# A change to a kernel

A Trainium2 kernel in raw Bass. Each change is traced through the code before it is run; then its result is given, and at the end why.

## The inputs

From the reference program:

~~~python
D_MODEL = 1024
BATCH = 1
SEQ = 512
DEPTH = 1
MIX_WIDTH = D_MODEL
ATTN_WIDTH = MIX_WIDTH // 2
SSM_WIDTH = MIX_WIDTH - ATTN_WIDTH
HEAD_DIM = 64
N_HEADS = ATTN_WIDTH // HEAD_DIM
DILATED_BRANCHES = ((128, 1), (512, 4), (2048, 16))
BLOCK = 128
SSM_GROUP = 16
N_SSM_GROUPS = SSM_WIDTH // SSM_GROUP
STATE_DIM = 64
D_FF = 2816
IN_WIDTH = 3 * ATTN_WIDTH + SSM_WIDTH
NORM_EPS = 1e-6
DT_MIN = 1e-3
DT_MAX = 1e-1
DEPTH_2 = 2
D_MIX = D_MODEL
D_POOL = D_MIX // 2
D_HGRN = D_MIX - D_POOL
POOL_WINDOWS = (2, 4, 8, 16)
N_POOL_GROUPS = len(POOL_WINDOWS)
POOL_GROUP_DIM = D_POOL // N_POOL_GROUPS
HGRN_HEADS = 4
HGRN_HEAD_DIM = D_HGRN // HGRN_HEADS
CHUNK = 64
D_IN = D_POOL + 4 * D_HGRN
D_FF_2 = ((8 * D_MODEL // 3 + 127) // 128) * 128
ALPHA = (2.0 * DEPTH_2) ** 0.25
BETA = (8.0 * DEPTH_2) ** -0.25
LN_EPS = 1e-5
RMS_EPS = 1e-6
_drawn_inputs = setup_inputs
def setup_inputs(seed=0):
    out = dict(first_inputs(seed))
    for name, value in second_inputs(seed + 1).items():
        if name != "x":
            out[name + "_2"] = value
    return out
def setup_inputs(seed=0):
    import zlib
    import numpy as np
    out = dict(_drawn_inputs(seed))
    spreads = {}
    factors = {'a_re': 64.0,
     'b_glu': 8.0,
     'ffn2_post_g': 3.235,
     'pool_scale_2': 8.0,
     'hgrn_norm_g_2': 24.543,
     'b_re': 2.845,
     'b_im': 2.882,
     'c_re': 2.846,
     'c_im': 2.725}
    for name, (base, spread) in spreads.items():
        noise = np.random.default_rng([zlib.crc32(name.encode()), seed]).standard_normal(out[name].shape)
        drawn = base * np.exp(spread * noise) if base else spread * noise
        out[name] = __import__('jax').numpy.asarray(drawn.astype(out[name].dtype))
    for name, factor in factors.items():
        out[name] = (out[name] * factor).astype(out[name].dtype)
    return out
~~~

## The kernel

This version passes the check below. Parts that the changes do not touch are left out, as marked.

~~~python
import math
import concourse.bass as bass
from concourse import mybir
P = 128
T = 512
D = 1024
KD = D // P
NF = 2816 // P
F32 = mybir.dt.float32
F32R = mybir.dt.float32r
U8 = mybir.dt.uint8
ALU = mybir.AluOpType
ACT = mybir.ActivationFunctionType
AX_X = mybir.AxisListType.X
MUL, ADD, SUB = ALU.mult, ALU.add, ALU.subtract
# ... lines 16 to 18 left out
EARLY = 2
# ... lines 20 to 48 left out
def stream_plan():
# ... lines 50 to 58 left out
    def rows(name, nk, nn):
# ... lines 60 to 82 left out
    def then_inc(self, *a):
        return self
# ... lines 85 to 100 left out
    def done(self, name, *keys, empties=()):
        n = self.count[name] = self.count.get(name, 0) + 1
        if self.counting:
            for key in keys:
                assert key not in self.value, key
                self.value[key] = (name, n)
            for use in empties:
                self.emptied.setdefault(use, []).append((name, n))
        return self.sem(name), 1
    def at(self, key):
        if self.counting:
            return None, 0
        name, n = self.value[key]
        return self.sem(name), n
# ... lines 115 to 124 left out
        self.before = {}
        self.held = set()
        self.turn = 0
    def take(self, use, hold=False):
        if use in self.of:
# ... lines 130 to 139 left out
def build(nc, x_d, w_d, cst_d, s5_d, att_d, msk_d, out_d):
    n_units = w_d.shape[0]
    S = Steps(nc)
    B = Banks()
    top = [1152]
    def at(name, shape, dt, offset=None):
        size = math.prod(shape[1:]) * (1 if dt == U8 else 4)
        if offset is None:
            offset = top[0]
            top[0] += (size + 31) // 32 * 32
        return nc.alloc_sbuf_tensor_at(name, list(shape), dt, offset=offset)
    X = at("X", [P, KD, T], F32)
# ... lines 152 to 167 left out
    Rb = at("Rb", [P, T], F32)
    MUb = at("MUb", [P, T], F32)
# ... lines 170 to 173 left out
    sq = at("sq", [P, T], F32)
# ... lines 175 to 191 left out
    Y, _ = ar("Y", [P, KD, T], F32)
# ... lines 193 to 209 left out
    FS, _ = ar("FS", [P, 64, 2, 16], F32, o_wr)
    XS, _ = ar("XS", [P, 64, 2, 16], F32, o_wr + 8192)
# ... lines 212 to 220 left out
    FT, _ = ar("FT", [P, 4, T], F32)
    TT, _ = ar("TT", [P, 4 * T], F32)
# ... lines 223 to 227 left out
    PA, _ = ar("PA", [P, 2, 16 + T], F32)
# ... lines 229 to 231 left out
    def bank(use):
        return bank_t[B.of.get(use, 0)]
    def c(name, i=None, n=1):
        a, b = COLS[name]
        return cst[:, a:b] if i is None else cst[:, a + i:a + i + n]
# ... lines 237 to 245 left out
    NEXT = {"f1": "m1", "m1": "f2", "f2": "a0", "a0": "h0", "h0": "b0", "b0": "a1", "a1": "h1", "h1": "b1"}
    def tensor_program(pe):
        pos = [0]
        def tile(n=1):
# ... lines 250 to 253 left out
            ends = (("unit", u),) if t + n == 8 else ()
            h = u % NS
            return whi[:, h, t * P:(t + n) * P], wlo[:, h, t * P:(t + n) * P], ends
        def open_bank(use, hold=False):
# ... lines 258 to 268 left out
        def gemm_group(use, fresh, keys=(), mid=None, idle=0):
# ... lines 270 to 273 left out
            for i in range(4):
                hi, lo, ends = tiles[i] = tile()
# ... lines 276 to 283 left out
            for i in range(4):
                hi, lo, ends = tiles[i]
# ... lines 286 to 288 left out
            for k in range(1, KD):
# ... lines 290 to 292 left out
                for i in range(4):
                    hi, lo, ends = tile()
                    last = k == KD - 1
# ... lines 296 to 301 left out
        def gemm_tokens(use, toks, fresh, mid, idle=0):
# ... lines 303 to 305 left out
            for k in range(KD):
                hi, lo, ends = tile(4)
                last = k == KD - 1
# ... lines 309 to 323 left out
        def row(use, nk, mh, ml, hk, lk, fresh, keys=(), mid=None):
            b = open_bank(use, True)
            for k in range(nk):
                hi, lo, ends = tile()
# ... lines 328 to 335 left out
        def half_rows(st, hk, lk):
            for nb in range(4):
                b = open_bank((st, "row", nb), True)
                for k in range(4):
                    hi, lo, ends = tile()
# ... lines 341 to 344 left out
        def rest_rows(st, hk, lk, mid=None):
            for nb in range(4):
                b = bank((st, "row", nb))
                for k in range(4, 8):
                    hi, lo, ends = tile()
# ... lines 350 to 373 left out
        def spread(slot, use, made, idle=0):
# ... lines 375 to 382 left out
        def rms_cols(tag, perm=False):
            b = open_bank((tag, "cols"))
            for name, src in (("acc", acc), ("sq", sq)):
                pe.wait_ge(*S.at((name, tag)))
                for p_ in range(2 if perm else 1):
                    last = name == "sq" and p_ == (1 if perm else 0)
                    col_sums(src[:, :], b, name == "acc" and not p_, (("full", (tag, "cols")),) if last else (), p_ == 1)
        def rms_mid(st, perm=False):
# ... lines 391 to 411 left out
        def ffn_out_rows(st, mid=None):
# ... lines 413 to 416 left out
        def out_ln(st, nk, rows):
            for nb in rows(ln_mid(st, nk)):
                if nb == 3:
                    for k in range(4):
                        bank_squares(st, k)
                elif nb > 3:
                    bank_squares(st, nb)
            keep_on(open_bank((st, "mean")), 4)
            pe.wait_ge(*S.at(("Y", st, 7)))
            col_sums(Y[:, 7, :], bank((st, "sum z")), False, (("full", (st, "sum z")),))
            pe.wait_ge(*S.at(("sq", st)))
            col_sums(sq[:, :], bank((st, "sum zz")), False, (("full", (st, "sum zz")),))
            spread(1, (st, "mean"), ("spread", (st, "mean")))
            spread(0, (st, "scale"), ("spread", (st, "scale")), 3)
            B.let_go((st, "sum z"))
            B.let_go((st, "sum zz"))
# ... lines 433 to 578 left out
        def mixer_2(st):
            def level(li):
                for h in range(4):
                    use = (st, "level", li, h)
                    b = open_bank(use)
                    if h == 0:
                        pe.wait_ge(*S.at(("QP", st, li)))
                        pe.wait_ge(*S.at(("KS", st, li)))
# ... lines 587 to 650 left out
            for g in range(4):
                b = open_bank((st, "pool", g))
                hi, lo, ends = tile()
# ... lines 654 to 679 left out
    def scalar_program(act):
# ... lines 681 to 684 left out
        def hi(u):
            next_hi[0] = u + 1
            act.wait_ge(landed[u % NS], 16 * (u // NS + 1))
            act.activation(whi[:, u % NS, :], wraw[:, u % NS, :], ACT.Copy).then_inc(*S.done("weights_hi", ("hi", u)))
        def table(func):
            act.activation(epsc[:, 3:4], epsc[:, 0:1], func)
        def split_hi(st, k, src, scale=1.0):
            act.activation(Hh[:, k, :], src, ACT.Copy, scale=scale).then_inc(*S.done("moving_hi", ("Hh", st, k)))
        def pre_norm(st, g, k, free):
# ... lines 694 to 696 left out
            if k == 0:
                if free:
                    act.wait_ge(*S.at(("full", ((free, "post"), "cols"))))
                act.activation(acc[:, :], X[:, k, :], ACT.Square).then_inc(*S.done("squares", ("acc 0", st)))
            if k == KD - 1:
                act.activation(sq[:, :], X[:, k, :], ACT.Square).then_inc(*S.done("squares", ("sq", st)))
# ... lines 703 to 706 left out
        def rms_mid(st, k, n=4):
# ... lines 708 to 711 left out
            if k == KD - 1:
                if st == "m1":
                    act.wait_ge(*S.at(("gate", "f1", NF - 1)))
# ... lines 715 to 717 left out
                act.activation(Rb[:, :], bank((st, "rms"))[:, :], ACT.Copy).then_inc(
                    *S.done("scales", ("Rb", st), empties=[(st, "rms")]))
        def scale_x(st):
            for k in range(KD):
                act.wait_ge(*S.at(("Hl", st, k)))
                act.activation(X[:, k, :], X[:, k, :], ACT.Copy, scale=ALPHA).then_inc(
                    *S.done("scales", ("X scaled", st, k)))
        def ffn(st, rms, arena_free, side=None, tmp_free=()):
            for j in range(0, NF, 2):
# ... lines 727 to 752 left out
                for i in range(2):
                    act.wait_ge(*S.at(("product", st, j + i)))
                    act.activation(Ah[:, j + i, :], tmp[2 + i][:, :], ACT.Copy).then_inc(
# ... lines 756 to 763 left out
        def out_rms(st, nk, ends, y_free, before):
            for nb in range(KD):
                hi_to(ends[nb] - 1)
                row = bank((st, "row", nb))[:, :]
                act.wait_ge(*S.at(("full", (st, "row", nb))))
                if nb == KD - 1:
                    table(ACT.Sqrt)
                    act.wait_ge(*S.at(("full", (before, "cols"))))
                    act.activation(sq[:, :], row, ACT.Square).then_inc(*S.done("squares", ("sq", (st, "post"))))
                if nb == 0:
                    for key in y_free:
                        act.wait_ge(*S.at(key))
                act.activation(Y[:, nb, :], row, ACT.Copy).then_inc(
                    *S.done("rows_out", ("Y", st, nb), empties=[(st, "row", nb)]))
                if nb < KD - 1:
                    act.wait_ge(*S.at(("Y", st, nb)))
                if nb == 0:
                    act.wait_ge(*S.at(("full", (before, "cols"))))
                    act.activation(acc[:, :], Y[:, nb, :], ACT.Square).then_inc(
                        *S.done("squares", ("acc 0", (st, "post"))))
                elif nb < KD - 1:
                    square(st, nb, Y[:, nb, :])
        def post_norm(st, then, g, small_free):
            act.wait_ge(*S.at(small_free))
            rms_root((st, "post"), 4)
            hi_to(START[then])
            for k in range(KD):
                act.wait_ge(*S.at(("x", st, k)))
                if g:
                    pre_norm(then, g, k, st)
                else:
                    if k == 0:
                        act.wait_ge(*S.at(("H free", st)))
                    split_hi(then, k, X[:, k, :])
        def out_ln(st, nk, ends, then, li, acc_free, used):
            for nb in range(KD):
                if nb == 3:
                    hi_to(ends[nb] - nk + nk // 2 + 1)
                    act.wait_ge(*S.at(("full", (st, "mu"))))
                    if used:
                        act.wait_ge(*S.at(used))
                    act.activation(MUb[:, :], bank((st, "mu"))[:, :], ACT.Copy).then_inc(
                        *S.done("scales", ("mu", st), empties=[(st, "mu")]))
                hi_to(ends[nb] - 1)
                if nb == KD - 1:
                    table(ACT.Sqrt)
                if nb == 3:
                    act.wait_ge(*S.at(("Y centred", st, 0)))
                    act.wait_ge(*S.at(acc_free))
                    act.activation(acc[:, :], Y[:, 0, :], ACT.Square).then_inc(*S.done("squares", ("acc 0", st)))
                    for k in range(1, 4):
                        act.wait_ge(*S.at(("Y centred", st, k)))
                        square(st, k, Y[:, k, :])
                elif nb > 3:
                    act.wait_ge(*S.at(("Y", st, nb)))
                    if nb < KD - 1:
                        square(st, nb, Y[:, nb, :])
                    else:
                        act.activation(sq[:, :], Y[:, nb, :], ACT.Square).then_inc(*S.done("squares", ("sq", st)))
# ... lines 823 to 832 stand in the diff
                    act.activation(Hh[:, k, :], Y[:, k, :], ACT.Identity, scale=lg, bias=lb_).then_inc(
                        *S.done("moving_hi", ("Hh", then, k)))
                act.activation(X[:, k, :], Y[:, k, :], ACT.Identity, scale=lg, bias=lb_).then_inc(
                    *S.done("rows_out", ("X", st, k)))
        def s5_small():
            yield
            def S_(i):
                return sp5[:, i, :]
            act.activation(S_(0), c("log_dt"), ACT.Exp).then_inc(*S.done("s5_act", "dt"))
            yield
            act.wait_ge(*S.at("dt a"))
            act.activation(S_(3), S_(1), ACT.Exp).then_inc(*S.done("s5_act", "magnitude"))
# ... lines 845 to 847 left out
            act.activation(S_(6), S_(5), ACT.Sin, scale=0.5).then_inc(*S.done("s5_act", "sine"))
            act.activation(S_(7), S_(5), ACT.Sin, scale=-0.5, bias=epsc[:, 2:3]).then_inc(*S.done("s5_act", "cosine"))
# ... lines 850 to 852 left out
            for g2 in range(2):
                for ri, src in enumerate((Bre, Bim)):
                    dst = B2.rearrange("p (a g n) -> p a g n", g=2, n=16)[64 * ri:64 * ri + 64, :, g2, :]
                    act.activation(dst, src[64 * g2:64 * g2 + 64, :, :], ACT.Copy).then_inc(
# ... lines 857 to 860 left out
        def mixer_1():
# ... lines 862 to 869 left out
            for m in range(4):
                act.activation(U2[:, :, m, :], bank(("u", m))[:, :].rearrange("p (g n) -> p g n", n=16), ACT.Copy,
                               scale=rcol[:, 4 + m:5 + m]).then_inc(*S.done("s5_act", ("U2", m), empties=[("u", m)]))
            def turn_u(q):
                act.wait_ge(*S.at(("full", ("turn u", q))))
                src = bank(("turn u", q))[0:64, :].rearrange("p (g j s) -> p g j s", g=4, s=2)
                act.activation(Up[0:64, 4 * q:4 * q + 4, :], src[:, :, :, 0], ACT.Copy)
                act.activation(Up[64:128, 4 * q:4 * q + 4, :], src[:, :, :, 1], ACT.Copy).then_inc(
                    *S.done("s5_act", ("Up", q), empties=[("turn u", q)]))
            def turn_w(q):
                act.wait_ge(*S.at(("full", ("turn w", q))))
                for s in range(2):
                    src = bank(("turn w", q))[:, s * 256:(s + 1) * 256].rearrange("p (r g q) -> p g r q", r=2, g=2)
                    ins = act.activation(W1[:, 2 * q + s, :, :, :], src, ACT.Copy)
# ... lines 884 to 892 left out
            for m in range(4):
                act.activation(Vt[:, m, :], bank(("v", m))[:, :], ACT.Copy, scale=rcol[:, m:m + 1]).then_inc(
                    *S.done("s5_act", ("Vt", m), empties=[("v", m)]))
            turn_w(7)
            def inputs(q):
                act.wait_ge(*S.at(("full", ("inputs", q))))
                v4 = bank(("inputs", q))[:, :].rearrange("p (a g j) -> p a g j", a=4, g=2)
                for g2 in range(2):
                    dst = FS[64 * g2:64 * g2 + 64, :, 0, 4 * q:4 * q + 4].rearrange("p j a -> p a j")
                    ins = act.activation(dst, v4[0:64, :, g2, :], ACT.Copy)
# ... lines 903 to 907 left out
            def lags(q):
                act.wait_ge(*S.at(("full", ("lags", q))))
                par = q % 2
                act.activation(Kr[0:16, 8 * (q // 2) + par:8 * (q // 2) + 8:2, :],
                               bank(("lags", q))[0:16, :].rearrange("p (s n) -> p s n", s=4), ACT.Copy).then_inc(
                    *S.done("s5_act", ("Kr", q), empties=[("lags", q)]))
            def attention():
                for u in range(-3, len(units)):
                    if 0 <= u + 1 < len(units):
# ... lines 917 to 920 left out
                        act.activation(s, s, ACT.Copy, scale=rcol[:, o + 2:o + 3]).then_inc(
# ... lines 922 to 933 left out
            def values(h):
                hb = h // 2
                if h % 2:
                    act.wait_ge(*S.at(("full", ("values", hb, 1))))
                    if h in (1, 3):
                        act.activation(Qf[:, hb, :], bank(("values", hb))[:, :], ACT.Copy).then_inc(
                            *S.done("rows_out", ("early", hb), empties=[("values", hb)]))
                    else:
                        act.activation(Hh[:, hb, :], bank(("values", hb))[:, :], ACT.Copy).then_inc(
                            *S.done("moving_hi", ("Hh", "m1o", hb)))
            def s5_out():
                act.wait_ge(*S.at("recurrence"))
                for g2 in range(2):
                    act.activation(XS2[64 * g2:64 * g2 + 64, :, g2:32:2], XS[64 * g2:64 * g2 + 64, :, g2, :],
                                   ACT.Copy).then_inc(*S.done("s5_act", ("XS2 act", g2)))
                yield
                for q in range(8):
                    if q % 2:
# ... lines 952 to 955 left out
                        act.activation(dst, src, ACT.Copy).then_inc(
                            *S.done("s5_act", ("Y2 act", q), empties=[("ssm", q)]))
                    yield
                for cb in range(4):
# ... lines 960 to 964 left out
                    act.activation(yh[:, cb, :], yg[:, cb, :], ACT.Copy).then_inc(*S.done("moving_hi", ("yh", cb)))
# ... lines 966 to 972 left out
            for u in heads:
# ... lines 974 to 976 left out
                if u == 16:
                    act.wait_ge(*S.at(("H free", "m1")))
                    for hb in range(2):
                        act.wait_ge(*S.at(("early", hb)))
# ... lines 981 to 996 left out
            ends = [p + 32 + 4 * (nb + 1) if nb < 4 else p + 48 + KD * (nb - 3) for nb in range(KD)]
            out_rms("m1o", KD, ends, [("Hl", "m1o", 7), ("full", ("glu", 3))], "m1")
            post_norm("m1o", "f2", "g_f2pre", "recurrence")
        def mixer_2(l, st, arena_free, before):
# ... lines 1001 to 1005 left out
            for h in range(4):
                b = bank(((st, "f"), h))
                act.activation(FT[:, h, :], b[:, :], ACT.Sigmoid).then_inc(*S.done("silu", ("FT raw", st, h)))
                act.activation(KS[:, h, :], b[:, :], ACT.Sigmoid, scale=-1.0).then_inc(
# ... lines 1010 to 1014 left out
            for h in range(4):
                act.activation(QP[:, h, :], bank(((st, "q"), h))[:, :], ACT.Copy, scale=P ** -0.5).then_inc(
# ... lines 1017 to 1020 left out
            for m in range(4):
                act.activation(V2[:, m, :], bank(((st, "v"), m))[:, :], ACT.Copy).then_inc(
# ... lines 1023 to 1027 left out
            for g in range(4):
                act.activation(U3[:, g, 16:16 + T], bank(((st, "u"), g))[:, :], ACT.Copy).then_inc(
# ... lines 1030 to 1043 left out
            def outputs(h):
                use = (st, "outputs", h)
                act.wait_ge(*S.at(("full", use)))
                act.activation(Oh[:, h, :], bank(use)[:, :], ACT.Copy).then_inc(*S.done("rows_out", ("Oh raw", st, h)))
# ... lines 1048 to 1055 left out
            def pooled_split(g):
# ... lines 1057 to 1059 left out
                act.activation(Ph[:, g, :], tmp[g][:, :], ACT.Copy).then_inc(*S.done("moving_hi", ("Ph", st, g)))
# ... lines 1061 to 1098 left out
            ends = [p + 20 + 4 * (nb + 1) if nb < 4 else p + 36 + KD * (nb - 3) for nb in range(KD)]
            out_ln(so, KD, ends, NEXT[st], 3 * l + 1, ("full", (st, "head cols", 2)), None)
        def row_ends(st):
            return [START[st + " out"] + NF * (nb + 1) for nb in range(KD)]
        act.wait_ge(cst_in, 16)
        act.activation(identr[:, :], ident, ACT.Copy).then_inc(*S.done("scales", "identr"))
# ... lines 1105 to 1129 left out
    def vector_program(dve):
# ... lines 1131 to 1135 left out
        def lo(u):
# ... lines 1137 to 1140 left out
            dve.tensor_tensor(wlo[:, u % NS, :], wraw[:, u % NS, :], f32(whi[:, u % NS, :]), SUB).then_inc(
                *S.done("weights_lo", ("lo", u)))
        def split_lo(st, k, src, scale=None, empties=()):
# ... lines 1144 to 1149 left out
        def spread_cols(cols, slot, use, tag):
# ... lines 1151 to 1155 left out
            dve.tensor_tensor(colr[:, slot, 1, :], cols, f32(colr[:, slot, 0, :]), SUB).then_inc(
# ... lines 1157 to 1160 left out
        def rms_recip(tag, use, n=4):
# ... lines 1162 to 1164 left out
        def ffn(st, rms, arena_free, side=None):
            for j in range(0, NF, 2):
# ... lines 1167 to 1176 left out
                if rms:
                    if j == 0:
                        dve.wait_ge(*S.at(("Rb", st)))
                    for i in range(2):
                        if j:
                            dve.wait_ge(*S.at(("product", st, j - 2 + i)))
                        dve.tensor_tensor(tmp[i][:, :], gate[i], Rb[:, :], MUL).then_inc(
                            *S.done("gates", ("gate in", st, j + i), empties=[((st, j), i)]))
                for i in range(2):
# ... lines 1186 to 1188 left out
                    keys = (("product", st, j + i),) + ((("last product", st, i),) if j == NF - 2 else ())
# ... lines 1190 to 1194 left out
                for i in range(2):
                    dve.wait_ge(*S.at(("Ah", st, j + i)))
                    dve.tensor_tensor(Al[:, j + i, :], tmp[2 + i][:, :], f32(Ah[:, j + i, :]), SUB).then_inc(
# ... lines 1198 to 1200 left out
        def add_square(st, k, tag):
# ... lines 1202 to 1207 left out
            dve.tensor_tensor(acc[:, :], bank((st, "square", k))[:, :], acc[:, :], ADD).then_inc(
                *S.done("sums", *keys, empties=[(st, "square", k)]))
        def out_rms(st, ends):
            for nb in range(KD):
                lo_to(ends[nb] - 1)
                if 0 < nb < KD - 1:
                    add_square(st, nb, (st, "post"))
        def post_norm(st, then, post_g, pre_g):
            rms_recip((st, "post"), (st, "post rms"))
            dve.wait_ge(*S.at(("full", (st, "post rms"))))
            dve.wait_ge(*S.at(("Y", st, KD - 1)))
# ... lines 1219 to 1222 left out
            def rest(k):
                if k == 0:
                    dve.wait_ge(*S.at(("H free", st)))
                split_lo(then, k, X[:, k, :], c(pre_g, k) if pre_g else None)
            for k in range(KD):
                bk = bank((st, "x", k % 2))
                if k > 1:
                    dve.wait_ge(*S.at(("x", st, k - 2)))
                keys = (("post y", st, k),) + ((("post a", st),) if k == KD - 1 else ())
                dve.tensor_tensor(bk[:, :], Y[:, k, :], b[:, :], MUL).then_inc(
                    *S.done("rows", *keys, empties=[(st, "post rms")] if k == KD - 1 else []))
                dve.wait_ge(*S.at(("post y", st, k)))
                dve.scalar_tensor_tensor(X[:, k, :], bk[:, :], post_g(k), X[:, k, :], MUL, ADD).then_inc(
                    *S.done("rows", ("x", st, k), empties=[(st, "x", k % 2)] if k > KD - 3 else []))
# ... lines 1237 to 1243 stand in the diff
                    dve.wait_ge(*S.at(("full", (st, "centre"))))
                    b = bank((st, "centre"))
                    dve.tensor_scalar(rcol[:, 16:20], b[:, 0:4 * WIDE:WIDE], 1.0 / 256, None, MUL).then_inc(
                        *S.done("columns", ("mean col", st)))
                    dve.tensor_scalar(rcol[:, 20:24], b[:, 0:4 * WIDE:WIDE], 1.0 / 512, None, MUL).then_inc(
                        *S.done("columns", ("half col", st), empties=[(st, "centre")]))
                if nb == 3:
                    lo_to(ends[nb] - nk + nk // 2 + 1)
                    dve.wait_ge(*S.at(("mean col", st)))
                    spread_cols(rcol[:, 16:20], 0, (st, "mu"), (st, "mu"))
                lo_to(ends[nb] - 1)
                dve.wait_ge(*S.at(("full", (st, "row", nb))))
                if nb < 4:
                    dve.wait_ge(*S.at(("X scaled", xs, nb)))
                else:
                    dve.wait_ge(*S.at(("X shifted", st, nb)))
                if nb == 0:
                    for key in y_free:
                        dve.wait_ge(*S.at(key))
                dve.scalar_tensor_tensor(Y[:, nb, :], bank((st, "row", nb))[:, :], half, X[:, nb, :], MUL, ADD).then_inc(
                    *S.done("rows", ("Y", st, nb), empties=[(st, "row", nb)]))
                if nb == 3:
                    dve.wait_ge(*S.at(("mu", st)))
                    dve.wait_ge(*S.at(("z", st, 3)))
                    for k in range(4):
                        dve.wait_ge(*S.at(("Y", st, k)))
                        dve.tensor_tensor(Y[:, k, :], Y[:, k, :], MUb[:, :], SUB).then_inc(
                            *S.done("rows", ("Y centred", st, k)))
# ... lines 1272 to 1274 left out
                    add_square(st, nb, st)
            z, zz = bank((st, "sum z")), bank((st, "sum zz"))
            dve.wait_ge(*S.at(("full", (st, "sum z"))))
            dve.wait_ge(*S.at(("half col", st)))
            dve.scalar_tensor_tensor(small[:, 0:4], z[:, 0:4 * WIDE:WIDE], 1.0 / D, rcol[:, 20:24], MUL, SUB).then_inc(
                *S.done("columns", ("mean", st), empties=[(st, "sum z")]))
            dve.wait_ge(*S.at(("mean", st)))
            dve.tensor_tensor(small[:, 4:8], small[:, 0:4], small[:, 0:4], MUL).then_inc(
                *S.done("columns", ("mean square", st)))
            spread_cols(small[:, 0:4], 1, (st, "mean"), (st, "mean"))
            dve.wait_ge(*S.at(("full", (st, "sum zz"))))
            dve.wait_ge(*S.at(("mean square", st)))
# ... lines 1287 to 1312 stand in the diff
        def then_(ins, *keys):
            ins.then_inc(*S.done("s5_dve", *keys))
        def s5_small():
            a_re, a_im = c("a_re"), c("a_im")
            def S_(i):
                return sp5[:, i, :]
            def PW(i, m):
                return pw[:, i, m, :]
            def vtt(o, a, b, op, *keys):
                dve.wait_ge(*S.latest("s5_dve"))
                then_(dve.tensor_tensor(o, a, b, op), *keys)
            def vts(o, a, s1, s2, op0, op1=None, *keys):
# ... lines 1325 to 1331 left out
            dve.tensor_copy(msk[:, :, :].rearrange("p a b -> p (a b)"),
                            Y[:, 0:2, :].rearrange("p a b -> p (a b)")).then_inc(*S.done("rows", "masks kept"))
# ... lines 1334 to 1339 left out
            vts(S_(4), S_(2), 1.0 / (2 * math.pi), magic, MUL, ADD)
            vts(S_(4), S_(4), magic, None, SUB)
# ... lines 1342 to 1345 left out
            vstt(S_(5), S_(4), -c1, S_(2), MUL, ADD)
            vstt(S_(5), S_(4), -c2, S_(5), MUL, ADD)
            vstt(S_(5), S_(4), -c3, S_(5), MUL, ADD)
# ... lines 1349 to 1355 left out
            vts(S_(9), S_(9), 1.0, None, ADD)
# ... lines 1357 to 1361 left out
            for m in range(2, 9):
                vtt(S_(10), PW(0, m - 1), PW(0, 1), MUL)
                vtt(S_(11), PW(1, m - 1), PW(1, 1), MUL)
                vtt(PW(0, m), S_(10), S_(11), SUB)
                vtt(S_(10), PW(0, m - 1), PW(1, 1), MUL)
                vtt(S_(11), PW(1, m - 1), PW(0, 1), MUL)
                vtt(PW(1, m), S_(10), S_(11), ADD)
# ... lines 1369 to 1380 left out
            vts(S_(10), PW(0, 1), -1.0, None, ADD)
# ... lines 1382 to 1483 left out
        def mixer_1():
# ... lines 1485 to 1521 left out
            def scaled(use, hb):
                dve.wait_ge(*S.at(("full", use)))
                dve.wait_ge(*S.at(("Rb", "m1")))
                for i in range(2):
                    dve.scalar_tensor_tensor(Qf[:, hb + i, :], bank((use, i))[:, :], 0.125, Rb[:, :], MUL, MUL).then_inc(
                        *S.done("rows", ("Qf", hb + i), empties=[(use, i)]))
                    dve.tensor_tensor(Kf[:, hb + i, :], bank((use, 2 + i))[:, :], Rb[:, :], MUL).then_inc(
                        *S.done("rows", ("Kf", hb + i), empties=[(use, 2 + i)]))
            scaled("qk0", 0)
            def scores(u):
# ... lines 1532 to 1540 left out
                dve.scalar_tensor_tensor(s[:, 0:n], Dp[:, T - n:T], -2.0 ** -(h + 1), bank(("scores", u))[:, 0:n], MUL,
                                         ADD).then_inc(*S.done("scores", ("score", u), empties=[("scores", u)]))
# ... lines 1543 to 1585 left out
            def with_skip():
# ... lines 1587 to 1592 left out
                dve.tensor_tensor(Kr[0:16, :, 0:16], Kr[0:16, :, 0:16], dsk, ADD).then_inc(*S.done("s5_dve", "lags"))
            def s5_out():
# ... lines 1595 to 1608 left out
                for cb in range(4):
                    dve.wait_ge(*S.at(("yh", cb)))
                    dve.tensor_tensor(yl[:, cb, :], yg[:, cb, :], f32(yh[:, cb, :]), SUB).then_inc(
# ... lines 1612 to 1634 left out
        def mixer_2(l, st):
# ... lines 1636 to 1638 left out
            for h in range(4):
                dve.wait_ge(*S.at(("FT raw", st, h)))
                dve.tensor_scalar(FT[:, h, :], FT[:, h, :], hcol[:, 8 + 4 * l + h:9 + 4 * l + h],
                                  hcol[:, 4 * l + h:4 * l + h + 1], MUL, ADD).then_inc(
# ... lines 1643 to 1650 left out
            def decays(li):
                n = (LEVELS + (P, 256))[li]
                dve.wait_ge(*S.at(("full", (st, "level", li - 1, 3) if li < 9 else (st, "far", P, 3))))
# ... lines 1654 to 1662 left out
                else:
                    dve.wait_ge(*S.at(("TT", st, li - 1)))
# ... lines 1665 to 1668 left out
                dve.wait_ge(*S.at(("QP", st, li - 1)))
                dve.tensor_tensor(q4[:, :, 1, :], q4[:, :, 1, :], Tm[:, :, 0:1].to_broadcast([P, nb, m]), MUL).then_inc(
                    *S.done("decays", ("QP", st, li)))
            def level(li):
                for h in range(4):
# ... lines 1674 to 1679 left out
                    if li:
                        dve.wait_ge(*S.at(("Sc", st, li - 1, h)))
# ... lines 1682 to 1684 left out
                    dve.copy_predicated(view, mk, src).then_inc(*S.done("decays", ("Sc", st, li, h), empties=[use]))
                decays(li + 1)
            def pooled(g):
# ... lines 1688 to 1691 left out
                dve.scalar_tensor_tensor(tmp[g][:, :], src[:, 16:16 + T], 1.0 / w, U3[:, g, 16:16 + T], MUL, SUB).then_inc(
                    *S.done("rows", ("pooled body", st, g)))
                dve.tensor_tensor(sq[:, 16 * g:16 * g + 16], src[:, 16:32], c("rcount", 16 * g, 16), MUL).then_inc(
                    *S.done("rows", ("window head", st, g)))
                dve.wait_ge(*S.at(("window head", st, g)))
                dve.tensor_tensor(tmp[g][:, 0:16], sq[:, 16 * g:16 * g + 16], U3[:, g, 16:32], SUB).then_inc(
                    *S.done("rows", ("pooled", st, g)))
            def pooled_split(g):
                dve.wait_ge(*S.at(("Ph", st, g)))
                dve.tensor_tensor(Pl[:, g, :], tmp[g][:, :], f32(Ph[:, g, :]), SUB).then_inc(
# ... lines 1702 to 1760 left out
            ends = [p + 20 + 4 * (nb + 1) if nb < 4 else p + 36 + KD * (nb - 3) for nb in range(KD)]
            out_ln(so, KD, ends, NEXT[st], st, 1.0, [], False)
        def row_ends(st):
            return [START[st + " out"] + NF * (nb + 1) for nb in range(KD)]
        dve.wait_ge(cst_in, 16)
        dve.tensor_scalar(gh[:, 0:8], c("g_f1post"), 0.5, None, MUL)
        dve.tensor_scalar(gh[:, 8:16], c("g_f2post"), 0.5, None, MUL).then_inc(*S.done("columns", "half gains"))
        lo(0)
        for k in range(KD):
            split_lo("f1", k, X[:, k, :], c("g_f1pre", k))
# ... lines 1771 to 1773 left out
        ffn("f1", True, (), side)
        out_rms("f1", row_ends("f1"))
        dve.wait_ge(*S.at("half gains"))
        post_norm("f1", "m1", lambda k: gh[:, k:k + 1], "g_mpre")
        mixer_1()
        ffn("f2", True, (("full", ("glu", 3)),))
        out_rms("f2", row_ends("f2"))
        post_norm("f2", "a0", lambda k: gh[:, 8 + k:9 + k], None)
        for l in range(2):
            a, h, b = f"a{l}", f"h{l}", f"b{l}"
            ffn(a, False, (("full", ("f2", "row", 7)),) if l == 0 else (("full", ("b0", "row", 7)),))
# ... lines 1785 to 1791 stand in the diff
                pool.wait_ge(*S.at(("hi", u)))
                pool.tensor_tensor(wlo[:, u % NS, :], wraw[:, u % NS, :], f32(whi[:, u % NS, :]), SUB).then_inc(
                    *S.done("weights_lo_pool", ("lo", u)))
        def pre_norm(st, before):
            if before == "m1o":
                pool.wait_ge(*S.at(("Hl", "m1o", 7)))
            for k in range(1, KD - 1):
                if before:
                    pool.wait_ge(*S.at(("x", before, k)))
                else:
                    pool.wait_ge(x_in[k], 16)
                if k > 1:
                    pool.wait_ge(*S.at(("acc add", st, k - 1)))
                pool.tensor_tensor(zsum[:, :], X[:, k, :], X[:, k, :], MUL).then_inc(*S.done("pool_sums", ("xx", st, k)))
# ... lines 1806 to 1809 left out
                pool.tensor_tensor(acc[:, :], acc[:, :], zsum[:, :], ADD).then_inc(*S.done("pool_sums", *keys))
        def gates(st):
            for j in range(NF):
                pool.wait_ge(*S.at(("silu", st, j)))
                pool.tensor_tensor(tmp[j % 2][:, :], tmp[j % 2][:, :], Rb[:, :], MUL).then_inc(
                    *S.done("pool_gates", ("gate", st, j)))
        def out_ln(st, xs, zsum_free):
            pool.wait_ge(*S.at(("Y", st, 1)))
            pool.wait_ge(*S.at(zsum_free))
            pool.tensor_tensor(zsum[:, :], Y[:, 0, :], Y[:, 1, :], ADD).then_inc(*S.done("pool_sums", ("z", st, 1)))
            for nb in range(2, 7):
                if nb == 3:
                    pool.wait_ge(*S.at(("mu", st)))
                    pool.wait_ge(*S.at(("X scaled", xs, KD - 1)))
                    for k in range(4, KD):
                        pool.tensor_tensor(X[:, k, :], X[:, k, :], MUb[:, :], SUB).then_inc(
                            *S.done("pool_rows", ("X shifted", st, k)))
                pool.wait_ge(*S.at(("Y", st, nb)))
                pool.wait_ge(*S.at(("full", (st, "centre"))))
                pool.wait_ge(*S.at(("z", st, nb - 1)))
                pool.tensor_tensor(zsum[:, :], zsum[:, :], Y[:, nb, :], ADD).then_inc(*S.done("pool_sums", ("z", st, nb)))
# ... lines 1831 to 1839 left out
        def by_group(ri):
            for pr in (8, 12):
                r = slice(64 * ri, 64 * ri + 64)
                dst = G2[64 * ri:64 * ri + 64, 2 * pr + ri:2 * pr + 8:2, :, :]
                ins = pool.tensor_tensor(dst, Ga[r, pr:pr + 4, :, :], Gt[r, pr:pr + 4, :, :], SUB)
            ins.then_inc(*S.done("s5_pool", ("G2 pool", ri)))
        def mixer_1():
# ... lines 1847 to 1854 left out
            p(wre, wre, Wt[:, :, :, :], SUB, ("wim pool", 2))
            p(wim, rr, bi, MUL, ("wim pool", 3))
            p(Wt[:, :, :, :], ri, br, MUL, ("wim pool", 4))
            p(wim, wim, Wt[:, :, :, :], ADD, ("wim pool", 5))
            cr = MUb[:, 0:256].rearrange("p (a b) -> p a b", b=16).unsqueeze(2).to_broadcast([P, 16, 9, 16])
            ci = MUb[:, 256:512].rearrange("p (a b) -> p a b", b=16).unsqueeze(2).to_broadcast([P, 16, 9, 16])
# ... lines 1861 to 1884 left out
            for j in range(63):
# ... lines 1886 to 1888 left out
                pool.tensor_tensor(XS[:, j + 1, :, :], st[:, :, 0:16], FS[:, j, :, :], ADD).then_inc(
                    *S.done("s5_pool", ("state half", j)))
                pool.wait_ge(*S.at(("state half", j)))
                keys = (("state", j),) + (("recurrence",) if j == 62 else ())
                pool.tensor_tensor(XS[:, j + 1, :, :], XS[:, j + 1, :, :], st[:, :, 16:32], ADD).then_inc(
                    *S.done("s5_pool", *keys))
                pool.wait_ge(*S.at(("state", j)))
        def mixer_2(st, a):
            pool.wait_ge(*S.at(("full", (a, "row", 7))))
            pool.memset(Sc[:, :, :, :], 0.0).then_inc(*S.done("pool_rows", ("scores zero", st)))
            pool.wait_ge(*S.at(("X", a, KD - 1)))
            pool.memset(U3[:, :, 0:16], 0.0)
            pool.memset(PA[:, :, 0:16], 0.0).then_inc(*S.done("pool_rows", ("margins", st)))
            kflat = KS[:, :, :].rearrange("p h t -> p (h t)")
            for li in range(2, 10):
                n = (LEVELS + (P, 256))[li]
# ... lines 1905 to 1910 left out
                else:
                    Tm = TT[:, 4 * T - 8 * T // m:4 * T - 4 * T // m]
                    pool.wait_ge(*S.at(("TT", st, li - 1)))
                Tm = Tm.rearrange("p (b s) -> p b s", s=2)
                pool.wait_ge(*S.at(("KS", st, li - 1)))
                pool.wait_ge(*S.at(("full", (st, "level", li - 1, 3) if li < 9 else (st, "far", P, 3))))
                pool.tensor_tensor(k4[:, :, 0, :], k4[:, :, 0, :], Tm[:, :, 1:2].to_broadcast([P, nb, m]), MUL).then_inc(
                    *S.done("pool_rows", ("KS", st, li)))
                o = 4 * T - 8 * T // n
                pool.tensor_tensor(TT[:, o:o + nb], Tm[:, :, 0], Tm[:, :, 1], MUL).then_inc(
                    *S.done("pool_rows", ("TT", st, li)))
            pool.wait_ge(*S.at(("margins", st)))
            for g in range(4):
# ... lines 1924 to 1928 left out
                for n in range(g + 1):
# ... lines 1930 to 1932 left out
                    pool.tensor_tensor(dst[:, 16:16 + T], src[:, 16:16 + T], src[:, 16 - d:16 - d + T], ADD).then_inc(
                        *S.done("pool_rows", *keys))
                    pool.wait_ge(*S.at(("window part", st, g, n)))
                    src = dst
        pool.memset(ones[:, :], 1.0).then_inc(*S.done("pool_rows", "ones"))
        pool.memset(epsc[:, 0:1], 1e-6)
        pool.memset(epsc[:, 1:2], 1e-5)
        pool.memset(epsc[:, 2:3], math.pi / 2).then_inc(*S.done("pool_rows", "eps"))
# ... lines 1941 to 1944 left out
        mixer_1()
        lo(START["f2"] // 8 + AHEAD)
        pre_norm("f2", "m1o")
        gates("f2")
        lo(START["a0"] // 8 + AHEAD)
        for l in range(2):
            a, h, b = f"a{l}", f"h{l}", f"b{l}"
            out_ln(a, a, ("full", ("b0", "sum z")) if l else ("full", (("f2", "post"), "cols")))
            lo(START[h] // 8 + AHEAD)
            mixer_2(h, a)
            out_ln(h + "o", h, ("full", (h, "head cols", 3)))
            lo(START[b] // 8 + AHEAD)
# ... lines 1957 to 1962 stand in the diff
                sp.wait_ge(*S.at(("unit", u - NS)))
            sp.dma_start(wraw[:, u % NS, :], w_d[u]).then_inc(landed[u % NS], 16)
        load(0)
        sp.dma_start(cst[:, :], cst_d).then_inc(cst_in, 16)
        for k in range(KD):
            sp.dma_start(X[:, k, :], x_d[:, k, :]).then_inc(x_in[k], 16)
            if k == 2:
                load(1)
            if k == 5:
                load(2)
        sp.dma_start(MUb[:, :], s5_d[:, 1, :]).then_inc(s5_in, 16)
        sp.dma_start(Y[:, 0:2, :], msk_d).then_inc(msk_in, 16)
# ... lines 1975 to 1991 left out
        for k in range(KD):
            sp.wait_ge(*S.at(("X", "b1", k)))
            sp.dma_start(out_d[:, k, :], X[:, k, :]).then_inc(stored, 16)
# ... lines 1995 to 1998 left out
    S.counting = False
    S.count = {}
# ... lines 2001 to 2098 left out
~~~

## The check

Each version is built for the chip and then run in the instruction-level simulator with its race detector on. The run must end, and the outputs must be finite and agree with the reference within bounds. A version can fail by a data race, a semaphore race, a deadlock, NaN or inf, wrong values, a read of memory that it has not written, or a refusal by the build. The simulator fills memory that was never written with NaN and refuses most reads of bytes that still belong to an earlier tile. The race detector takes semaphore waits and drains, with what follows from them, as order. Queue order serves between TensorE's matmuls and transposes, except in the row-tile case below; on another engine it does not order a compute instruction's write after an earlier compute instruction's read, whatever the distance. It also counts as data races, when nothing orders them, two engines on one PSUM bank and 32-partition quadrant, reads included; two matmuls from different row tiles of one tiling mode into one bank and quadrant; and two Pool instructions in which different Q7 cores both read or both write the same 16 partitions, the cores being counted from each operand's start partition. A wait on an engine's compute instruction covers its earlier compute instructions. Most reads of SBUF or PSUM bytes last written under another tensor's name are refused, padding included.

## Change 1, to the kernel above

~~~diff
--- before.py
+++ after.py
@@ -823,10 +823,18 @@
             act.wait_ge(*S.at(("variance", st)))
             act.activation(small[:, 12:16], small[:, 8:12], ACT.Sqrt, bias=epsc[:, 1:2]).then_inc(
                 *S.done("roots", ("root", st)))
+            if not then:
+                act.wait_ge(*S.at(("full", (st, "mean"))))
+                act.activation(MUb[:, :], bank((st, "mean"))[:, :], ACT.Copy).then_inc(
+                    *S.done("scales", ("mean copy", st), empties=[(st, "mean")]))
             if then:
                 hi_to(START[then])
                 act.wait_ge(*S.at(("H free", st)))
-            for k in range(KD):
+            else:
+                act.wait_ge(*S.at(("full", (st, "scale"))))
+                act.activation(Rb[:, :], bank((st, "scale"))[:, :], ACT.Copy).then_inc(
+                    *S.done("scales", ("scale copy", st), empties=[(st, "scale")]))
+            for k in range(KD if then else 6):
                 lg, lb_ = c("ln_g", li * 8 + k), c("ln_b", li * 8 + k)
                 act.wait_ge(*S.at(("normed", st, k)))
                 if then:
@@ -1237,7 +1245,7 @@
                 if k:
                     rest(k - 1)
             rest(KD - 1)
-        def out_ln(st, nk, ends, then, xs, half, y_free, last):
+        def out_ln(st, nk, ends, then, xs, half, y_free, last, li=0):
             for nb in range(KD):
                 if nb == 2:
                     lo_to(ends[nb] - nk + nk // 2)
@@ -1287,26 +1295,31 @@
             dve.scalar_tensor_tensor(small[:, 8:12], zz[:, 0:4 * WIDE:WIDE], 1.0 / D, small[:, 4:8], MUL, SUB).then_inc(
                 *S.done("columns", ("variance", st), empties=[(st, "sum zz")]))
             b1, b2 = bank((st, "mean")), bank((st, "scale"))
+            n, early = (6, EARLY + 1) if last else (KD, EARLY)
             def centred(k):
                 dve.tensor_tensor(Y[:, k, :], Y[:, k, :], b1[:, :], SUB).then_inc(
-                    *S.done("rows", ("mean off", st, k), empties=[(st, "mean")] if k == KD - 1 else []))
+                    *S.done("rows", ("mean off", st, k), empties=[(st, "mean")] if k == n - 1 else []))
             dve.wait_ge(*S.at(("root", st)))
             reciprocal(rcol[:, 0:4], small[:, 12:16], ("recip", st))
             spread_cols(rcol[:, 0:4], 0, (st, "scale"), (st, "scale"))
             dve.wait_ge(*S.at(("full", (st, "mean"))))
             dve.wait_ge(*S.at(("sq", st)))
-            for k in range(EARLY + last):
+            for k in range(early):
                 centred(k)
             dve.wait_ge(*S.at(("full", (st, "scale"))))
-            for k in range(KD):
-                if k >= EARLY + last:
+            for k in range(n):
+                if k >= early:
                     centred(k)
                 dve.wait_ge(*S.at(("mean off", st, k)))
                 dve.tensor_tensor(Y[:, k, :], Y[:, k, :], b2[:, :], MUL).then_inc(
-                    *S.done("rows", ("normed", st, k), empties=[(st, "scale")] if k == KD - 1 else []))
+                    *S.done("rows", ("normed", st, k), empties=[(st, "scale")] if k == n - 1 else []))
                 if k and not last:
                     dve.wait_ge(*S.at(("X", st, k - 1)))
                     split_lo(then, k - 1, X[:, k - 1, :])
+            for k in range(n, KD):
+                dve.wait_ge(*S.at(("normed", st, k)))
+                dve.tensor_scalar(X[:, k, :], Y[:, k, :], c("ln_g", li * 8 + k), c("ln_b", li * 8 + k), MUL, ADD).then_inc(
+                    *S.done("rows", ("X", st, k)))
             if not last:
                 dve.wait_ge(*S.at(("X", st, KD - 1)))
                 split_lo(then, KD - 1, X[:, KD - 1, :])
@@ -1785,7 +1798,7 @@
             out_ln(a, NF, row_ends(a), h, a, 0.5, [("X", "b0", 7)] if l else [], False)
             mixer_2(l, h)
             ffn(b, False, (("full", (h, "pool", 3)),))
-            out_ln(b, NF, row_ends(b), None if l else NEXT[b], b, 0.5, [("X", h + "o", 7)], l == 1)
+            out_ln(b, NF, row_ends(b), None if l else NEXT[b], b, 0.5, [("X", h + "o", 7)], l == 1, 3 * l + 2)
     def gpsimd_program(pool):
         def lo(u):
             if u in pool_lo:
@@ -1957,6 +1970,16 @@
             out_ln(b, b, ("full", (h + "o", "sum z")))
             if not l:
                 lo(START["a1"] // 8 + AHEAD)
+        pool.wait_ge(*S.at(("mean copy", "b1")))
+        pool.wait_ge(*S.at(("sq", "b1")))
+        for k in (6, 7):
+            pool.tensor_tensor(Y[:, k, :], Y[:, k, :], MUb[:, :], SUB).then_inc(
+                *S.done("pool_rows", ("mean off", "b1", k)))
+        pool.wait_ge(*S.at(("scale copy", "b1")))
+        for k in (6, 7):
+            pool.wait_ge(*S.at(("mean off", "b1", k)))
+            pool.tensor_tensor(Y[:, k, :], Y[:, k, :], Rb[:, :], MUL).then_inc(
+                *S.done("pool_rows", ("normed", "b1", k)))
     def sync_program(sp):
         def load(u):
             if u >= NS:
~~~

### Trace

1. The diff, hunk by hunk.
 - ACT `out_ln`: when `then` is None it copies bank `(st, "mean")` into `MUb` ("mean copy"), later copies bank `(st, "scale")` into `Rb` ("scale copy"), and shortens the affine loop to k = 0..5.
 - DVE `out_ln` signature: a new `li=0`.
 - DVE body: `n, early = (6, 3)` when last, otherwise (8, 2). The centring and scaling loops stop at n, the `empties` move to k == n-1, and a new tail writes `X[:, 6..7, :]` with `tensor_scalar`.
 - DVE caller: passes `3 * l + 2`.
 - Pool: after the layer loop it subtracts `MUb` from Y 6 and 7, then multiplies them by `Rb`, signalling on `pool_rows`.

2. When does the new path run? `then` is None only in the call for b with l == 1, so st = "b1". There `last` is `l == 1`, so n = 6 and early = 3. For every other stage n = 8 and early = EARLY = 2, which equals the old `EARLY + last` with last False. Those stages keep their instructions. The new `li` is 3*1+2 = 5, and columns `li * 8 + k` are 46 and 47. ACT's printed mixer_2 call uses `3 * l + 1` for the "o" stage, so +2 for b fits that spacing. ACT's own b1 argument lies in left-out lines.

3. Do all the keys exist, once each? ("mean off", b1, k) comes from DVE for 0..5 and from Pool for 6, 7. ("normed", b1, k) has the same split. ("X", b1, k) comes from ACT for 0..5 and from DVE for 6, 7. There is no duplicate for the assertion in `done`, and the store waits on X 0..7 all have a producer.

4. Can the waits form a cycle? ACT waits for variance (DVE), writes root, waits for full mean (PE), copies, then waits for full scale. PE's scale spread needs DVE's reciprocal columns, which need only root. DVE runs centred(0..2), waits for full scale, finishes k = 0..5, then waits for normed 6 and 7. Pool needs mean copy, sq, then scale copy. Neither ACT copy waits on Pool or on DVE's normed. The chain ends, so no deadlock appears here.

5. Is `MUb` still being read when ACT overwrites it? Its readers in b1 are DVE's "Y centred" and Pool's "X shifted". DVE waits for ("X shifted", b1, nb) for nb 4..7 before producing Y 4..7, and variance comes later on DVE. ACT's wait on variance therefore covers both readers. `Rb` was last read in the f2 stage as far as printed, far upstream of this chain. These writes are ordered.

6. Are Pool's writes to Y 6 and 7 ordered after their readers? ACT's square of Y 6 and its direct Square of Y 7 are covered by Pool's wait on ("sq", "b1"). Pool's zsum read of Y 6 reaches PE's sum z, then DVE's mean, then variance, and ACT's mean copy follows that. PE's `col_sums(Y[:, 7, :], ...)` also precedes full sum z. Pool's operands are all SBUF float32, so the no-PSUM rule for Pool is respected. The multiply waits for both the subtraction and scale copy. No fault appears here.

7. Is DVE's write of X 6 and 7 ordered? It waits for normed k from Pool, which stands behind the entire variance chain, including DVE's earlier reads of X 6 and 7. Pool's shift of them was also waited for. The store waits for the X key. This closes too.

8. Who else reads the PSUM bank of `(st, "mean")`? ACT's new lines are `act.wait_ge(*S.at(("full", (st, "mean"))))` followed by an activation with input `bank((st, "mean"))[:, :]`. DVE's lines are `dve.wait_ge(*S.at(("root", st)))`, the reciprocal, `spread_cols`, waits for full mean and sq, then centred(0), whose operand is `b1[:, :]`, the same bank over 128 partitions and 512 columns. Does anything place one after the other? ACT's copy is issued after root, and DVE's wait on root covers nothing later than root. ACT's copy waits only for variance and full mean, both ahead of centred(0). The name "mean copy" is waited for only by Pool. The left-out bodies of `reciprocal` and `spread_cols` are unchanged and are called between root and centred, without this new key. PE's spread of scale does not consume the copied bank either; the added `empties` entry matters only when that bank is taken again. So centred(0), centred(1) and centred(2) on DVE and the ACT copy are mutually unordered reads of one bank in all four quadrants.

9. Is a pair of reads harmless? The Trainium skill's page "PSUM — Partial Sum Buffer" states that two different engines on one bank and quadrant at once raise `PSUM_COLLISION`, a ScalarE read with a VectorE read included, and that the readers mostly get wrong data. The check counts such reads as a race. Before the change, DVE was the only reader of this bank after PE filled it.

10. The scale bank repeats the pattern. ACT waits for ("full", (st, "scale")) and reads `bank((st, "scale"))` into `Rb`. DVE waits for the same key and reads `b2[:, :]` for k = 0. ACT's first wait on ("normed", b1, 0) comes after its copy, and DVE never waits for "scale copy". Both engines leave one PE signal for one bank, a second unordered pair.

11. Weighing: the SBUF handoffs, key counts and operands hold. The missing order between ACT's copies and DVE's reads of the mean and scale banks is independent of timing in a detector that takes waits and drains, with what follows from them, as order. The forecast is a PSUM bank conflict, reported as a data race, met first at the mean bank in b1.

Verdict before the run: it fails with a data race (chance of passing: 4 in 100).

### Result

The version failed with a data race.

~~~text
PsumBankConflict: PSUM bank conflict (core 0): DVE READ(bank4) and the earlier Activation READ(bank4) both use PSUM bank 4, partitions 0-31, and nothing orders them: the earlier instruction is Activation instruction #1308 and engine DVE is only synchronized with Activation instructions through #1307.
Prior Instruction I-18428 : ACT Activation wait:S[matmul]>=824 out=[dt.float32@MUb_66_set:[[512, 128], [1, 512]]] in=[dt.float32@bank4_set:[[512, 128], [1, 512]], 0, 1, 0] func=ActivationFunctionType.Copy  update:S[scales]++1
Current Instruction I-22420 : DVE TensorTensor wait:S[squares]>=86 out=[dt.float32@Y_83_set:[[4096, 128], [1, 512]]] in=[dt.float32@Y_83_set:[[4096, 128], [1, 512]], dt.float32@bank4_set:[[512, 128], [1, 512]]] op=AluOpType.subtract  update:S[rows]++1
~~~

## Trying a fix

Steps 8 and 10 found it. Activation #1308 is the "mean copy" of bank 4 into `MUb`; DVE, synchronized only through #1307, reads that bank in `centred(0)`. DVE has to wait for both copies, since ACT must copy early for Pool; the scale bank needs the same.

~~~diff
--- before.py
+++ after.py
@@ -1305,7 +1305,11 @@
             dve.wait_ge(*S.at(("full", (st, "mean"))))
             dve.wait_ge(*S.at(("sq", st)))
+            if last:
+                dve.wait_ge(*S.at(("mean copy", st)))
             for k in range(early):
                 centred(k)
             dve.wait_ge(*S.at(("full", (st, "scale"))))
+            if last:
+                dve.wait_ge(*S.at(("scale copy", st)))
             for k in range(n):
                 if k >= early:
~~~

Every DVE read of each bank in b1 now follows ACT's copy of it. No cycle arises: the mean copy needs variance and PE's spread, and the scale copy needs the columns that DVE spreads before either new wait. No key or increment is added. What remains is a fault that the first one hid, in the handoffs of `MUb`, `Rb`, Y or X, or in ACT's unprinted gain columns; the printed waits make one unlikely. Chance of passing: 88 in 100.

The patched version passed the check.

The run confirms the missing order; no chip ran the patched version. The patch cures the fault: in b1, DVE's reads of both banks follow ACT's copies. It gives up the overlap of those copies with DVE's first subtractions and first multiply. The scale hunk was not tested alone. "ACT must copy early for Pool" is too strong: ACT could instead wait for DVE's last "mean off", with Pool's subtraction later.

## Why change 1 failed

The deciding rule stands in the check and in the Trainium skill's PSUM page: two engines on one bank and quadrant need order, reads included. A shared full signal from TensorE does not order its two readers, and "root" covers ACT only up to itself. In the passing kernel DVE was the only printed reader of this bank in this stage, so no second reader needed ordering.

A chip can be harmed (not run): that page reports `PSUM_COLLISION` and mostly wrong reads for ScalarE and VectorE reads that overlap. The scale readers are released by the same TensorE signal.

The trace in hindsight. Step 8 decided it, by finding the copy behind "root" with no DVE wait on "mean copy"; step 9 supplied the rule. The scale-bank pair of step 10 was not reported, since the run stopped first; the patched version does not have it, because DVE waits for "scale copy". Step 6 leaned on left-out TensorE lines for how `zsum` reaches "sum z", step 2 on left-out lines for ACT's `li`, and step 8 on the unprinted bodies of `reciprocal` and `spread_cols`. The patched version, which keeps the Pool handoffs, supports the SBUF and no-deadlock findings for the check.

To carry over. When a change adds a second engine reading a PSUM bank, look, wherever the two share a 32-partition quadrant, for an order between the readers: a wait by one on the other's completion, direct or through a third engine; a shared producer signal, or a wait on an instruction issued just before the new read, does not order the two.
